# A change to a kernel

A Trainium2 kernel in Tile. Each change is traced through the code before it is run; then its result is given, and at the end why.

## The reference

~~~python
import math
import jax, jax.numpy as jnp
from jax import lax
import numpy as np
D_MODEL = 1024
BATCH = 1
SEQ = 1024
DEPTH = 1
CHUNK = 64
Q_BLOCK = 128
N_HEADS_A = 8
NOPE_DIM = 64
ROPE_DIM = 32
V_DIM_A = 64
Q_LORA = 384
KV_LORA = 256
N_HEADS_B = 8
HEAD_DIM_B = 64
WIDTH_A = N_HEADS_A * V_DIM_A
WIDTH_B = N_HEADS_B * HEAD_DIM_B
ROPE_THETA = 10000.0
EPS = 1e-6
SPLITS = (Q_LORA, KV_LORA, ROPE_DIM, WIDTH_A, WIDTH_B, WIDTH_B, WIDTH_B,
          N_HEADS_B, WIDTH_B, D_MODEL, D_MODEL)
D_IN = sum(SPLITS)
kernel_name = "hybrid_mla_fox_gated_block"
def rms_norm(x, w):
    xf = x.astype(jnp.float32)
    y = xf * lax.rsqrt(jnp.mean(xf * xf, axis=-1, keepdims=True) + EPS)
    return (y * w.astype(jnp.float32)).astype(x.dtype)
def rope_angles(positions):
    inv_freq = ROPE_THETA ** (-jnp.arange(0, ROPE_DIM, 2, dtype=jnp.float32) / ROPE_DIM)
    ang = positions.astype(jnp.float32)[..., None] * inv_freq
    return jnp.cos(ang), jnp.sin(ang)
def apply_rope(x, cos, sin):
    x1, x2 = jnp.split(x.astype(jnp.float32), 2, axis=-1)
    y = jnp.concatenate([x1 * cos - x2 * sin, x2 * cos + x1 * sin], axis=-1)
    return y.astype(x.dtype)
def chunk_causal_mask(lo, hi):
    qp = lo + jnp.arange(Q_BLOCK)
    kp = jnp.arange(hi)
    return (kp[None, :] // CHUNK) <= (qp[:, None] // CHUNK)
def mla_attention(q_nope, q_rope, k_nope, k_rope, v):
    seq = q_nope.shape[1]
    scale = 1.0 / math.sqrt(NOPE_DIM + ROPE_DIM)
    outs = []
    for i in range(seq // Q_BLOCK):
        lo, hi = i * Q_BLOCK, (i + 1) * Q_BLOCK
        s = (jnp.einsum('bqhd,bkhd->bhqk', q_nope[:, lo:hi], k_nope[:, :hi],
                        preferred_element_type=jnp.float32)
             + jnp.einsum('bqhr,bkr->bhqk', q_rope[:, lo:hi], k_rope[:, :hi],
                          preferred_element_type=jnp.float32)) * scale
        s = jnp.where(chunk_causal_mask(lo, hi), s, -jnp.inf)
        p = jax.nn.softmax(s, axis=-1).astype(v.dtype)
        outs.append(jnp.einsum('bhqk,bkhd->bqhd', p, v[:, :hi]))
    return jnp.concatenate(outs, axis=1)
def fox_attention(q, k, v, log_f):
    seq = q.shape[1]
    scale = 1.0 / math.sqrt(HEAD_DIM_B)
    cum = jnp.swapaxes(jnp.cumsum(log_f, axis=1), 1, 2)
    outs = []
    for i in range(seq // Q_BLOCK):
        lo, hi = i * Q_BLOCK, (i + 1) * Q_BLOCK
        s = jnp.einsum('bqhd,bkhd->bhqk', q[:, lo:hi], k[:, :hi],
                       preferred_element_type=jnp.float32) * scale
        s = s + (cum[:, :, lo:hi, None] - cum[:, :, None, :hi])
        qp = lo + jnp.arange(Q_BLOCK)
        kp = jnp.arange(hi)
        s = jnp.where(kp[None, :] <= qp[:, None], s, -jnp.inf)
        p = jax.nn.softmax(s, axis=-1).astype(v.dtype)
        outs.append(jnp.einsum('bhqk,bkhd->bqhd', p, v[:, :hi]))
    return jnp.concatenate(outs, axis=1)
def setup_inputs(seed: int = 0) -> dict:
    key = jax.random.key(seed)
    ks = jax.random.split(key, 24)
    f32 = jnp.float32
    nrm = lambda k, shape, s: jax.random.normal(k, shape, f32) * s
    gain = lambda k, n: 1.0 + 0.05 * jax.random.normal(k, (DEPTH, n), f32)
    x = jax.random.normal(ks[0], (BATCH, SEQ, D_MODEL), f32)
    c = jax.random.normal(ks[1], (BATCH, D_MODEL), f32)
    offset = jax.random.randint(ks[2], (BATCH, 1), 0, 4096, dtype=jnp.int32)
    positions = offset + jnp.arange(SEQ, dtype=jnp.int32)[None, :]
    return {
        "x": x,
        "c": c,
        "positions": positions,
        "w_ada": nrm(ks[3], (DEPTH, D_MODEL, 3 * D_MODEL), 0.5 * D_MODEL ** -0.5),
        "b_ada": nrm(ks[4], (DEPTH, 3 * D_MODEL), 0.02),
        "norm_w": gain(ks[5], D_MODEL),
        "w_in": nrm(ks[6], (DEPTH, D_MODEL, D_IN), D_MODEL ** -0.5),
        "b_f": jax.random.uniform(ks[7], (DEPTH, N_HEADS_B), f32, 1.0, 5.0),
        "q_lora_norm_w": gain(ks[8], Q_LORA),
        "kv_lora_norm_w": gain(ks[9], KV_LORA),
        "w_uq": nrm(ks[10], (DEPTH, Q_LORA, N_HEADS_A * (NOPE_DIM + ROPE_DIM)), Q_LORA ** -0.5),
        "w_ukv": nrm(ks[11], (DEPTH, KV_LORA, N_HEADS_A * (NOPE_DIM + V_DIM_A)), KV_LORA ** -0.5),
        "qn_nope_a": gain(ks[12], NOPE_DIM),
        "qn_rope_a": gain(ks[13], ROPE_DIM),
        "kn_nope_a": gain(ks[14], NOPE_DIM),
        "kn_rope_a": gain(ks[15], ROPE_DIM),
        "qn_b": gain(ks[16], HEAD_DIM_B),
        "kn_b": gain(ks[17], HEAD_DIM_B),
        "w_branch_a": nrm(ks[18], (DEPTH, WIDTH_A, D_MODEL), WIDTH_A ** -0.5),
        "w_branch_b": nrm(ks[19], (DEPTH, WIDTH_B, D_MODEL), WIDTH_B ** -0.5),
        "w_out": nrm(ks[20], (DEPTH, D_MODEL, D_MODEL), D_MODEL ** -0.5),
    }
def reference(x, c, positions, w_ada, b_ada, norm_w, w_in, b_f, q_lora_norm_w,
              kv_lora_norm_w, w_uq, w_ukv, qn_nope_a, qn_rope_a, kn_nope_a,
              kn_rope_a, qn_b, kn_b, w_branch_a, w_branch_b, w_out):
    B, S, _ = x.shape
    cos, sin = rope_angles(positions)
    split_points = np.cumsum(SPLITS)[:-1].tolist()
    for l in range(DEPTH):
        ada = c @ w_ada[l] + b_ada[l]
        shift, scale, gate = jnp.split(ada, 3, axis=-1)
        h = rms_norm(x, norm_w[l]) * (1.0 + scale[:, None, :]) + shift[:, None, :]
        proj = h @ w_in[l]
        (cq, ckv, k_rope, gate_a, q_b, k_b, v_b, f_b, gate_b,
         mg_a, mg_b) = jnp.split(proj, split_points, axis=-1)
        q = (rms_norm(cq, q_lora_norm_w[l]) @ w_uq[l]).reshape(B, S, N_HEADS_A, NOPE_DIM + ROPE_DIM)
        q_nope, q_rope = q[..., :NOPE_DIM], q[..., NOPE_DIM:]
        kv = (rms_norm(ckv, kv_lora_norm_w[l]) @ w_ukv[l]).reshape(B, S, N_HEADS_A, NOPE_DIM + V_DIM_A)
        k_nope, v_a = kv[..., :NOPE_DIM], kv[..., NOPE_DIM:]
        q_nope = rms_norm(q_nope, qn_nope_a[l])
        q_rope = apply_rope(rms_norm(q_rope, qn_rope_a[l]), cos[:, :, None, :], sin[:, :, None, :])
        k_nope = rms_norm(k_nope, kn_nope_a[l])
        k_rope = apply_rope(rms_norm(k_rope, kn_rope_a[l]), cos, sin)
        o_a = mla_attention(q_nope, q_rope, k_nope, k_rope, v_a).reshape(B, S, WIDTH_A)
        y_a = o_a * jax.nn.silu(gate_a)
        qb = rms_norm(q_b.reshape(B, S, N_HEADS_B, HEAD_DIM_B), qn_b[l])
        kb = rms_norm(k_b.reshape(B, S, N_HEADS_B, HEAD_DIM_B), kn_b[l])
        vb = v_b.reshape(B, S, N_HEADS_B, HEAD_DIM_B)
        log_f = jax.nn.log_sigmoid(f_b.astype(jnp.float32) + b_f[l].astype(jnp.float32))
        o_b = fox_attention(qb, kb, vb, log_f).reshape(B, S, WIDTH_B)
        y_b = o_b * jax.nn.silu(gate_b)
        merged = (jax.nn.sigmoid(mg_a) * (y_a @ w_branch_a[l])
                  + jax.nn.sigmoid(mg_b) * (y_b @ w_branch_b[l]))
        x = x + gate[:, None, :] * (merged @ w_out[l])
    return x
_drawn_inputs = setup_inputs
def setup_inputs(seed=0):
    import zlib
    import numpy as np
    out = dict(_drawn_inputs(seed))
    spreads = {}
    factors = {'b_ada': 5.072,
     'norm_w': 4.421,
     'q_lora_norm_w': 8.0,
     'kv_lora_norm_w': 8.0,
     'w_uq': 3.202,
     'qn_nope_a': 8.0,
     'qn_rope_a': 8.0,
     'kn_nope_a': 8.0,
     'kn_rope_a': 8.0,
     'qn_b': 8.0,
     'kn_b': 8.0}
    for name, (base, spread) in spreads.items():
        noise = np.random.default_rng([zlib.crc32(name.encode()), seed]).standard_normal(out[name].shape)
        drawn = base * np.exp(spread * noise) if base else spread * noise
        out[name] = __import__('jax').numpy.asarray(drawn.astype(out[name].dtype))
    for name, factor in factors.items():
        out[name] = (out[name] * factor).astype(out[name].dtype)
    return out
~~~

## The kernel

This version passes the check below. Parts that the changes do not touch are left out, as marked.

~~~python
from collections import deque
from contextlib import ExitStack
import numpy as np
import concourse.bass as bass
import concourse.bacc as bacc
import concourse.tile as tile
from concourse import mybir
from concourse.bass_utils import run_bass_kernel_spmd
F32 = mybir.dt.float32
F32R = mybir.dt.float32r
BF16 = mybir.dt.bfloat16
I32 = mybir.dt.int32
AF = mybir.ActivationFunctionType
ALU = mybir.AluOpType
AX = mybir.AxisListType
PSUM = bass.MemoryType.PSUM
P = 128
S = 1024
D = 1024
KT = 8
ST = 8
H = 8
EPS = 1e-6
NEG = -1.0e30
MAGIC = 12582912.0
def _two_pi_parts(bits=7, n=5):
    rest, out = 2.0 * np.pi, []
    for _ in range(n):
        e = np.floor(np.log2(rest))
        q = 2.0 ** (e - bits + 1)
        c = np.floor(rest / q) * q
        out.append(float(c))
        rest -= c
    return out
class Slots:
    def __init__(self, pool, prefix, count, width):
        self.prefix, self.width, self.n = prefix, width, 0
        self.free, self.held, self.pools = deque(), {}, {}
        self.add(pool, count)
    def add(self, pool, count):
        for _ in range(count):
            tag = f"{self.prefix}{len(self.pools)}"
            self.pools[tag] = pool
            self.free.append(tag)
    def get(self, shape, dtype, name):
# ... lines 46 to 50 left out
        t = self.pools[tag].tile([P, self.width], dtype, tag=tag, name=f"{name}_{tag}_{self.n}")[0:shape[0], 0:n]
# ... lines 52 to 57 left out
    def put(self, *tiles):
        for t in tiles:
            self.free.append(self.held.pop(id(t))[1])
class Net:
    STEP = 2550.0
    def __init__(self, ctx, tc, t):
        self.ctx, self.tc, self.nc, self.t = ctx, tc, tc.nc, t
        self.pe_time = 0.0
        self.fill_from = 0.0
    def rsqrt(self, ssq, n, count, tag):
        nc, pool = self.nc, self.sp
        v, y, a = (pool.tile([P, 32], F32, tag=f"rs_{q}", name=f"{q}_{tag}", bufs=2)[:, 0:n] for q in "vya")
        nc.vector.tensor_scalar(out=v, in0=ssq, scalar1=1.0 / count, scalar2=EPS, op0=ALU.mult, op1=ALU.add)
        nc.vector.tensor_scalar(out=y.bitcast(I32), in0=v.bitcast(I32), scalar1=-0.5, scalar2=float(0x5F3759DF),
                                op0=ALU.mult, op1=ALU.add)
        for _ in range(3):
            nc.vector.scalar_tensor_tensor(out=a, in0=y, scalar=-0.5, in1=y, op0=ALU.mult, op1=ALU.mult)
            nc.vector.tensor_tensor(out=a, in0=a, in1=v, op=ALU.mult)
            nc.vector.scalar_tensor_tensor(out=y, in0=a, scalar=1.5, in1=y, op0=ALU.add, op1=ALU.mult)
        return y
    def load_w(self, src, shape, name):
        raw = self.U.get(shape, F32, f"raw_{name}")
        self.nc.sync.dma_start(raw, src)
        return raw
# ... lines 82 to 99 left out
    def mm(self, out, l, r, start, stop):
        n = int(np.prod(r.shape[1:]))
        self.pe_time += max(4 * n / 2.4, 213.0) if r.dtype == F32 else n / 2.4 + 2
        self.nc.tensor.matmul(out, lhsT=l, rhs=r, start=start, stop=stop)
    def mm3(self, out, lh, ll, rh, rl, start, stop):
        self.mm(out, lh, rh, start, False)
        self.mm(out, lh, rl, False, False)
        self.mm(out, ll, rh, False, stop)
    def transpose(self, out, in_):
        self.pe_time += 107.0
        self.nc.tensor.transpose(out=out, in_=in_, identity=self.ident)
    def bank(self, tag, name):
        pool = self.ps2 if tag in "sng" else self.ps
        return pool.tile([P, 1024 if tag == "s" else 512], F32, tag=tag, bufs=self.bufs[tag], name=name)
    def fill_to(self, t):
        while self.fill is not None and self.pe_time < t and self.pe_time >= self.fill_from:
            r = next(self.fill, None)
            if r is None:
                self.fill = None
            elif r:
                self.fill_from = self.pe_time + (r if len(self.fbanks) == 1 else 0.0)
    def consts(self):
        nc, t, U = self.nc, self.t, self.U
        cp = self.cp
        self.ident = cp.tile([P, P], F32, name="ident")
        nc.sync.dma_start(self.ident, t["ident"])
        self.vec = cp.tile([P, t["vec"].shape[1]], F32, name="vec")
# ... lines 127 to 129 left out
        self.pos = cp.tile([P, ST], I32, name="pos")
        nc.sync.dma_start(self.pos, t["pos"])
        self.ones = cp.tile([P, 1], F32, name="ones")
# ... lines 133 to 146 left out
        self.b1 = cp.tile([P, KT], F32, name="b1")
        nc.vector.tensor_scalar(out=self.b1, in0=self.b_scale, scalar1=1.0, scalar2=None, op0=ALU.add)
        self.vqa = cp.tile([P, 1], F32, name="vqa")
# ... lines 150 to 152 left out
        self.vqb = cp.tile([P, 1], F32, name="vqb")
        nc.vector.tensor_scalar(out=self.vqb, in0=self.vqb_raw, scalar1=0.125, scalar2=None, op0=ALU.mult)
        self.identb = cp.tile([P, P], BF16, name="identb")
        self.maskb = cp.tile([P, P], BF16, name="maskb")
# ... lines 157 to 204 left out
    GROUPS = ((0, 2), (2, 4), (4, 6), (6, 8))
    def phase0(self):
# ... lines 207 to 213 left out
        def load(kt):
            wada[kt] = [U.get([P, 4, 256], F32, f"wada{kt}{e}") for e in range(2)]
            for e in range(2):
                nc.sync.dma_start(wada[kt][e], t["w_ada"][kt][:, 4 * e:4 * e + 4])
            if kt % 2 == 0:
                gi = kt // 2
                cqw.append(self.load_w(t["w_cq"][:, kt:kt + 2], [P, 2, 384], f"cq{gi}"))
        for kt in range(4):
            load(kt)
        ssq = self.sp.tile([P, ST], F32, name="xssq")
        rs = {}
        def square(st):
            junk = Hs.get([P, 512], F32, f"junk{st}")
            nc.scalar.activation(junk.bitcast(BF16), xs[st], AF.Square, accum_out=ssq[:, st:st + 1])
            Hs.put(junk)
        def scale(pair):
            a, b = pair
            r = self.rsqrt(ssq[:, a:b + 1], 2, D, f"x{a}")
            nc.gpsimd.tensor_scalar(out=xs[a], in0=xs[a], scalar1=r[:, 0:1], scalar2=0.0, op0=ALU.mult, op1=ALU.add)
            nc.vector.tensor_scalar(out=xs[b], in0=xs[b], scalar1=r[:, 1:2], scalar2=None, op0=ALU.mult)
        def warm(n, src):
            for _ in range(n):
                self.transpose(self.warm_bank[:, 0:P], src[:, 0:P])
        pts = {}
        def turn(st):
            if st % 2 == 0:
                pt = self.bank("s", f"xt{st}")
                halves = [pt[:, 0:512], pt[:, 512:1024]]
            else:
                halves = [self.bank("t", f"xt{st}_{j}") for j in range(2)]
            for k in range(KT):
                self.transpose(halves[k // 4][:, (k % 4) * P:(k % 4 + 1) * P], xs[st][:, k * P:(k + 1) * P])
            pts[st] = halves
            U.put(xs[st])
        def evac(st, engines):
            cols = slice(st * P, (st + 1) * P)
            for j, e in enumerate(engines):
                src = pts[st][j].rearrange("p (k c) -> p k c", k=4)
                (nc.scalar.copy if e == "a" else nc.vector.tensor_copy)(xT[:, 4 * j:4 * j + 4, cols], src)
        parts, gss, pas = {}, {}, {}
        col = lambda rc: self.c_col[:, rc:rc + 1]
        def shares(kt):
            return ((0, 1, 2, 3, 4), (), (), (5, 6, 7)) if kt == 0 else ((0, 1, 2), (), (), (3, 4, 5, 6, 7)) if kt == 1 else (((0, 1), (2, 3, 4, 5), (7,), (6,)) if kt % 2 else ((0, 1), (2, 3, 4, 5), (7,), (6,)))
        def ada_v(kt):
            w, acc = wada[kt], parts[kt][:, 0]
            for i, rc in enumerate(shares(kt)[0]):
                x = w[rc // 4][:, rc % 4]
                if i == 0:
                    nc.vector.tensor_scalar(out=acc, in0=x, scalar1=col(rc), scalar2=None, op0=ALU.mult)
                else:
                    nc.vector.scalar_tensor_tensor(out=acc, in0=x, scalar=col(rc), in1=acc, op0=ALU.mult, op1=ALU.add)
# ... lines 265 to 279 left out
        def ada_p(kt, j):
            w = wada[kt]
            for i, rc in enumerate(shares(kt)[3]):
                self.mm(pas[kt, j], w[rc // 4][:, rc % 4, j * P:(j + 1) * P], col(rc).broadcast_to([P, 64]), i == 0, False)
        def ada_p2(kt):
            for j in range(2):
                pas[kt, j] = self.bank("t", f"pada{kt}_{j}")[:, 0:64]
                ada_p(kt, j)
        def ada_sum(kt):
# ... lines 289 to 303 left out
            gss[kt] = gs = self.sp.tile([P, 2], F32, tag="gs", bufs=3, name=f"gs{kt}")
# ... lines 305 to 310 left out
        def modulate(kt):
            gs = gss.pop(kt)
            nc.vector.tensor_scalar(out=xT[:, kt], in0=xT[:, kt], scalar1=gs[:, 1:2], scalar2=gs[:, 0:1],
                                    op0=ALU.mult, op1=ALU.add)
            nc.scalar.copy(hi[:, kt], xT[:, kt])
        def low(kt):
            nc.vector.tensor_tensor(out=lo[:, kt], in0=xT[:, kt], in1=hi[:, kt].bitcast(F32), op=ALU.subtract)
# ... lines 318 to 385 left out
    def lat_evac(self, src, n, st, lat):
        nc = self.nc
        if st % 4 == 0:
            self.lssq[lat] = self.sp.tile([P, 4], F32, tag=f"{lat}ssq", bufs=2, name=f"{lat}ssq{st}")
            self.lraw[lat], self.ltiles[lat] = [], []
        per = 1024 // n
        if st % 4 % per == 0:
            self.ltiles[lat].append(self.U.get([P, per, n], F32, f"{lat}raw{st}"))
        raw = self.ltiles[lat][-1][:, st % 4 % per]
        self.lraw[lat].append(raw)
        nc.scalar.copy(raw, src)
        nc.scalar.activation(src, raw, AF.Square, accum_out=self.lssq[lat][:, st % 4:st % 4 + 1])
    def lat_scale(self, n, g, lat):
        nc = self.nc
        r = self.rsqrt(self.lssq[lat], 4, n, f"{lat}{g}")
        for i, raw in enumerate(self.lraw[lat]):
            nc.gpsimd.tensor_scalar(out=raw, in0=raw, scalar1=r[:, i:i + 1], scalar2=0.0, op0=ALU.mult, op1=ALU.add)
        self.lready[lat, g] = self.lraw[lat], self.ltiles[lat]
# ... lines 404 to 417 left out
    def latents(self):
# ... lines 419 to 428 left out
        kvw = []
        for i, (a, b) in enumerate(((0, 3), (3, 6), (6, 8))):
            kvw.append((a, b, self.load_w(t["w_ckv"][:, a:b], [P, b - a, 296], f"ckv{i}")))
        self.kr = self.sp.tile([P, ST, 32], F32, name="kr_raw")
        self.z = self.sp.tile([P, H, ST], F32, name="z")
        def cq(st, o):
            sl = slice(st * P, (st + 1) * P)
            for kt in range(KT):
                wh, wl = self.cqw[kt // 2]
                self.mm3(o, hi[:, kt, sl], lo[:, kt, sl], wh[:, kt % 2], wl[:, kt % 2], kt == 0, kt == KT - 1)
        def ckv(st, o):
            sl = slice(st * P, (st + 1) * P)
            for a, b, (wh, wl) in kvs:
                for kt in range(a, b):
                    self.mm3(o, hi[:, kt, sl], lo[:, kt, sl], wh[:, kt - a], wl[:, kt - a], kt == 0, kt == KT - 1)
        def ckv_evac(st, o):
            nc.scalar.copy(self.kr[:, st], o[:, 256:288])
            nc.vector.tensor_tensor(out=self.z[:, :, st], in0=o[:, 288:296], in1=self.bf_row, op=ALU.add)
            self.lat_evac(o[:, 0:256], 256, st, "ckv")
# ... lines 448 to 456 left out
        cq(6, cq67[:, 0:384])
        kvs = [(a, b, self.split(w, f"ckv{i}")) for i, (a, b, w) in enumerate(kvw)]
        cq(7, cq67[:, 512:896])
        for pair in self.cqw:
# ... lines 461 to 467 left out
        def ckv1(st):
            if st % 2 == 0:
                accs[st // 2] = self.bank("s", f"ckv{st // 2}")
            ckv(st, accs[st // 2][:, st % 2 * 512:st % 2 * 512 + 296])
        def kev(st):
            ckv_evac(st, accs[st // 2][:, st % 2 * 512:])
# ... lines 474 to 501 left out
        for _, _, pair in kvs:
            U.put(*pair)
        self.uq = [self.split(w, f"uq{i}", scale=self.lq) for i, w in enumerate(uq)]
        kev(6)
        kev(7)
# ... lines 507 to 511 left out
    def krope(self):
# ... lines 513 to 516 left out
        ssq = sp.tile([P, ST], F32, name="kr_ssq")
# ... lines 518 to 527 left out
    def forget(self):
# ... lines 529 to 558 left out
        off = self.sp.tile([n, 1], F32, name="fg_off")
# ... lines 560 to 573 left out
    def g2q(self, sp):
        nc, U = self.nc, self.U
        cqh, cql = self.lat["cq"]
        ssq = self.sp.tile([P, 48], F32, tag="qssq", bufs=1, name=f"qssq{sp}")
        s2 = self.sp.tile([P, 32], F32, tag="qss2", bufs=1, name=f"qss2{sp}")
# ... lines 579 to 602 left out
        for e in range(2):
# ... lines 604 to 612 left out
            C = self.tab_q[0][:, st].unsqueeze(1).broadcast_to([P, H, 32])
# ... lines 614 to 621 left out
    def store(self, *items):
        for dst, src, slot in self.pending:
            self.nc.sync.dma_start(dst, src)
            slot[0].put(slot[1])
        self.pending = items
    def g2k(self, sp):
        nc, U = self.nc, self.U
        ckh, ckl = self.lat["ckv"]
        ssq = self.sp.tile([P, 16], F32, tag="kssq", bufs=1, name=f"kssq{sp}")
# ... lines 631 to 662 left out
    def g1b(self, hook):
        nc, t, U, Hs = self.nc, self.t, self.U, self.Hs
        w = {}
        def load(ci):
            if ci < 6:
                w[ci] = [self.load_w(t["w_b"][ci, :, 4 * e:4 * e + 4], [P, 4, 256], f"b{ci}_{e}") for e in range(2)]
        load(0)
        yield False
        w[0] = [self.split(x, f"b0_{e}") for e, x in enumerate(w[0])]
        yield False
        self.rows = []
        for ci in range(6):
            kind, half = ci // 2, ci % 2
            for sp in range(4):
# ... lines 677 to 689 left out
                for i in range(2):
                    st = 2 * sp + i
                    sl = slice(st * P, (st + 1) * P)
                    for kt in range(KT):
                        wh, wl = w[ci][kt // 4]
                        for e, (a, b) in enumerate(((self.hT_hi, wh), (self.hT_hi, wl), (self.hT_lo, wh))):
                            self.mm(acc[:, i * 256:(i + 1) * 256], a[:, kt, sl], b[:, kt % 4],
                                    kt == 0 and e == 0, kt == KT - 1 and e == 2)
# ... lines 698 to 706 left out
                else:
# ... lines 708 to 711 left out
                    if sp == 0:
                        ssq = self.sp.tile([P, 32], F32, tag="bssq", bufs=2, name=f"bssq{ci}")
# ... lines 714 to 718 left out
                    if sp == 3:
                        r = self.rsqrt(ssq, 32, 64, f"b{ci}_{sp}")
                        dst = (self.qb_d, self.kb_d)[kind]
                        items = []
                        for j, o in enumerate(outs):
                            nc.vector.tensor_tensor(out=o, in0=o, op=ALU.mult,
                                                    in1=r[:, 8 * j:8 * j + 8].unsqueeze(2).broadcast_to([P, 8, 64]))
# ... lines 726 to 735 left out
    def store_b(self, *items):
        for dst, src, slot in self.pending_b:
            self.nc.sync.dma_start(dst, src)
            slot[0].put(slot[1])
        self.pending_b = items
    def gate_row(self, ch):
# ... lines 742 to 752 left out
        if ch == 0:
            self.gcol = self.sp.tile([P, 8], F32, name="gcol")
# ... lines 755 to 768 left out
    def fbank(self, name):
        self.fturn += 1
        return self.bank(self.fbanks[self.fturn % len(self.fbanks)], name)
    def fillers(self):
# ... lines 773 to 776 left out
        def load(k):
            if k < len(chunks):
                kind, c = chunks[k]
                src = t["w_t"][c] if kind == "t" else t["w_br"][kind, c]
                w[k] = self.load_w(src, [P, KT, P], f"f{k}")
        def units(k):
            kind, c = chunks[k]
            return [("t", c, 0, sh) for sh in range(2)] if kind == "t" else [
                (kind, 2 * c + e, e, sh) for e in range(2) for sh in range(2)]
        def load_mg(u):
            if u[0] != "t":
                br, dt, _, sh = u
                mg[br, dt, sh] = m = Hs.get([P, 512], F32, f"mg{br}{dt}{sh}")
                nc.sync.dma_start(m, self.mg_d[8 * br + dt][:, sh * 512:(sh + 1) * 512])
        todo = [(k, u) for k in range(len(chunks)) for u in units(k)]
        def first():
            if 0 in w:
                w[0] = self.split(w[0], "f0")
            else:
                load(0)
        low, mA = [], {}
        yield from self.g1b(first)
        for pos, (k, u) in enumerate(todo):
            kind, c, e, sh = u
            for x in self.rows:
# ... lines 802 to 819 left out
            else:
                ops = []
                for kk in range(4):
                    yh, yl = self.y[4 * kind + kk]
                    ops += [(a[:, 4 * e + kk], b[:, sl]) for a, b in ((wh, yh), (wh, yl), (wl, yh))]
            for i, (a, b) in enumerate(ops):
                self.mm(acc, a, b, i == 0, i == len(ops) - 1)
                if i < len(ops) - 1:
# ... lines 828 to 854 left out
                        nc.vector.tensor_tensor(out=self.hT_lo[x], in0=mA[c1][:, x[2]], in1=self.hT_hi[x].bitcast(F32),
                                                op=ALU.subtract)
                        if s1:
                            U.put(mA.pop(c1))
                Hs.put(m)
            if last:
                U.put(*w.pop(k))
                if kind == "t" and k + 1 < len(chunks) and chunks[k + 1][0] != "t":
                    self.store_b()
                if kind == 0 and c == 7:
                    for kk in range(4):
                        U.put(*self.y[kk])
                    self.w_out_load(0)
            if kind == 1 and sh == 1 and c in (2, 3, 4, 5):
                self.w_out_split(0, c - 2)
            yield 1300. if kind == "t" and c < 8 else 1000.
    def w_out_load(self, c):
        self.wo[c] = [self.load_w(self.t["w_out"][c, k], [P, 2, 512], f"wo{c}{k}") for k in range(4)]
    def w_out_split(self, c, k):
        self.wo[c][k] = self.split(self.wo[c][k], f"wo{c}{k}", engine=self.nc.gpsimd)
    def load_y(self, br, k):
        self.y[4 * br + k] = self.load_w((self.ya_d if br == 0 else self.yb_d)[k], [P, S], f"y{br}{k}")
    def split_y(self, br, k):
        self.y[4 * br + k] = self.split(self.y[4 * br + k], f"y{br}{k}")
    def prep_a(self, n):
        nc, U = self.nc, self.U
        h = self.seq[n][1]
        spec = (("q", self.qa_d, self.vqa), ("k", self.ka_d, self.vka))
        srcs = []
        for nm, dram, vec in spec:
            src = U.get([P, ST, P], F32, f"{nm}s{n}")
            nc.sync.dma_start(src[:, :, 0:96], dram[:, :, h].rearrange("s p d -> p s d"))
            srcs.append(src)
        yield
        ops = []
        for (nm, dram, vec), src in zip(spec, srcs):
            hi, lo = U.get([P, S], F32R, f"{nm}1_{n}"), U.get([P, S], F32R, f"{nm}2_{n}")
            ops += [hi, lo]
            for g in range(2):
                pt = self.bank("t", f"{nm}t{n}{g}")
                for i in range(4):
                    self.transpose(pt[0:96, i * P:(i + 1) * P], src[:, g * 4 + i, 0:96])
                x = (slice(0, 96), slice(g * 512, (g + 1) * 512))
                nc.scalar.activation(hi[x], pt[0:96], AF.Copy, scale=vec[0:96])
                nc.vector.scalar_tensor_tensor(out=lo[x], in0=pt[0:96], scalar=vec[0:96], in1=hi[x].bitcast(F32),
                                               op0=ALU.mult, op1=ALU.subtract)
                if g == 1:
                    U.put(src)
                if (nm, g) == ("k", 1):
                    self.qk[n] = ops
                    qh, ql, kh, kl = (x[0:96] for x in ops)
                    self.passes[n] = [(qh, kh), (qh, kl), (ql, kh)]
                yield
    def prep_b(self, n):
        nc, U = self.nc, self.U
        h = self.seq[n][1]
        cols = slice(h * 64, h * 64 + P)
        x1, x2 = {}, {}
        def load(nm, dram):
            src = U.get([P, ST, P], F32, f"{nm}s{n}")
            nc.sync.dma_start(src, dram[:, :, cols].rearrange("s p d -> p s d"))
            return src
        def operands(nm, bias):
            for e in range(2):
                x1[nm, e] = U.get([P, S], F32R, f"{nm}1_{n + e}")
                x2[nm, e] = U.get([P, S], F32R, f"{nm}2_{n + e}")
                nc.sync.dma_start(x2[nm, e][64:68].bitcast(F32), bias[h + e])
        def group(nm, src, vec, g):
            pt = self.bank("t", f"{nm}t{n}{g}")
            for i in range(4):
                self.transpose(pt[:, i * P:(i + 1) * P], src[:, g * 4 + i])
            sl = slice(g * 512, (g + 1) * 512)
            own = (slice(0, 64), slice(64, 128))
            for e in range(2):
                nc.scalar.activation(x1[nm, e][own[e], sl], pt[own[e]], AF.Copy, scale=vec[own[e]])
            for e in range(2):
                hi = x1[nm, e][own[e], sl].bitcast(F32)
                lo, again = (x2[nm, e][0:64, sl], x1[nm, e][own[1 - e], sl])[::1 if nm == "q" else -1]
                nc.vector.scalar_tensor_tensor(out=lo, in0=pt[own[e]], scalar=vec[own[e]], in1=hi,
                                               op0=ALU.mult, op1=ALU.subtract)
                nc.gpsimd.tensor_scalar(out=again, in0=hi, scalar1=1.0, scalar2=0.0, op0=ALU.mult, op1=ALU.add)
            if g == 1:
                U.put(src)
        src = load("q", self.qb_d)
        yield
        operands("q", self.bq_d)
        group("q", src, self.vqb, 0)
        yield
        group("q", src, self.vqb, 1)
        yield
        src = load("k", self.kb_d)
        yield
        operands("k", self.bk_d)
        group("k", src, self.vkb, 0)
        for e in range(2):
            ops = (x1["q", e], x1["k", e], x2["q", e], x2["k", e])
            self.qk[n + e] = ops
            self.passes[n + e] = [(ops[0], ops[1]), (ops[2][0:68], ops[3][0:68])]
        yield
        group("k", src, self.vkb, 1)
        yield
    def load_v(self, n):
        br, h = self.seq[n]
        v = self.v[n] = self.U.get([P, ST, P], F32R, f"v{n}")
        self.nc.sync.dma_start(v.bitcast(F32), (self.va_d if br == "a" else self.vb_d)[:, :, h].rearrange("s p d -> p s d"))
    def scores(self, n, i):
        nc, pa = self.nc, self.sp
        br = self.seq[n][0]
        passes = self.passes[n]
        w = (i + 1) * P
        s = self.bank("n" if i < 4 else "s", f"s{n}_{i}")
        n0 = w if w <= 512 else (w // 2 + 127) // 128 * 128
        base = 0 if w <= 512 else 512 - n0
        segs = [(0, n0), (n0, w)][:1 if w <= 512 else 2]
        ql = slice(i * P, (i + 1) * P)
        for pi, (qq, kk) in enumerate(passes):
            for a, b in segs:
                last = pi == len(passes) - 1 and not (br == "b" and b == w)
                self.mm(s[:, base + a:base + b], qq[:, ql], kk[:, a:b], pi == 0, last)
        if i == 7:
            self.U.put(*self.qk.pop(n))
        sv = s[:, base:base + w]
        if br == "b":
            self.mm(sv[:, w - P:w], self.identb, self.maskb, False, True)
        else:
            nc.vector.memset(sv[0:64, w - 64:w], NEG)
        nm = pa.tile([P, 1], F32, tag="nm", bufs=4, name=f"nm{n}_{i}")
        nc.vector.tensor_reduce(out=nm, in_=sv, axis=AX.X, op=ALU.max, negate=True)
        p = self.Hs.get([P, 512], F32, f"p{n}_{i}") if i < 4 else self.U.get([P, S], F32, f"p{n}_{i}")
        self.p[n, i] = p
        def finish():
            sm = pa.tile([P, 1], F32, tag="sm", bufs=4, name=f"sm{n}_{i}")
            nc.scalar.activation(p[:, 0:w], sv, AF.Exp, bias=nm, accum_out=sm)
            yield
            rs = pa.tile([P, 1], F32, tag="rs", bufs=4, name=f"rs{n}_{i}")
            nc.vector.reciprocal(rs, sm)
            nc.gpsimd.tensor_scalar(out=p[:, 0:w], in0=p[:, 0:w], scalar1=rs, scalar2=0.0, op0=ALU.mult, op1=ALU.add)
            yield
        return finish()
    def turn(self, n, g, j):
        nc, pa = self.nc, self.sp
        i0 = max(j - 4 * g, 0)
        c0 = i0 * P
        pt = self.bank("t", f"pt{n}_{g}{j}")
        for i in range(i0, 4):
            self.transpose(pt[:, i * P:(i + 1) * P], self.p[n, 4 * g + i][:, j * P:(j + 1) * P])
        if j >= 4 * g:
            (self.U if g else self.Hs).put(self.p.pop((n, j)))
        pp = self.U.get([P, 2, 512], F32R, f"pp{n}_{g}{j}")
        ph, pl = pp[:, 0], pp[:, 1]
        nc.scalar.copy(ph[:, c0:], pt[:, c0:])
        nc.vector.tensor_tensor(out=pl[:, c0:], in0=pt[:, c0:], in1=ph[:, c0:].bitcast(F32), op=ALU.subtract)
        def product():
            v = self.v[n]
            if j == 0:
                self.o = self.bank("o", f"o{n}_{g}")
            o = self.o
            self.U.put(pp)
            if j < 4 * g + 3:
                self.mm(o[:, c0:], v[:, j], ph[:, c0:], j == 0, False)
                self.mm(o[0:64, c0:], v[:, j, 0:64], pl[:, c0:], False, False)
                return
            self.mm(o[0:64, c0:], v[:, j, 0:64], pl[:, c0:], False, False)
            self.mm(o[:, c0:], v[:, j], ph[:, c0:], False, True)
            if g:
                self.U.put(v)
            tmp = self.Hs.get([P, 512], F32, f"otmp{n}_{g}")
            nc.scalar.copy(tmp[0:64], o[64:128])
            if n % 2 == 0 and g == 0:
                self.opair = self.U.get([P, S], F32, f"op{n}")
            r0 = (n % 2) * 64
            sl = slice(g * 512, (g + 1) * 512)
            op = self.opair[:, sl]
            nc.vector.tensor_tensor(out=op[r0:r0 + 64], in0=o[0:64], in1=tmp[0:64], op=ALU.add)
            self.Hs.put(tmp)
            if n % 2 == 1:
                br, h = self.seq[n]
                gate = self.gates[n // 2]
                if n < 15:
                    nc.gpsimd.tensor_tensor(out=op, in0=op, in1=gate[:, sl], op=ALU.mult)
                    nc.sync.dma_start((self.ya_d if br == "a" else self.yb_d)[h // 2, :, sl], op)
                    if g:
                        self.U.put(self.opair, gate)
                elif g == 0:
                    nc.gpsimd.tensor_tensor(out=op, in0=op, in1=gate[:, sl], op=ALU.mult)
                else:
                    nc.vector.tensor_tensor(out=op, in0=op, in1=gate[:, sl], op=ALU.mult)
                    self.y[7] = hi, lo = self.U.get([P, S], F32R, "yhi7"), self.U.get([P, S], F32R, "ylo7")
                    for e in range(2):
                        sl = slice(512 * e, 512 * e + 512)
                        op = self.opair[:, sl]
                        nc.scalar.copy(hi[:, sl], op)
                        nc.vector.tensor_tensor(out=lo[:, sl], in0=op, in1=hi[:, sl].bitcast(F32), op=ALU.subtract)
                    self.U.put(self.opair, gate)
        return product
    def attention(self):
        N = len(self.seq)
        preps = {n: self.prep_a(n) for n in range(8)} | {n: self.prep_b(n) for n in range(8, N, 2)}
        parts = {}
        for n in range(2, 8):
            for k in (0, 1, 4, 6, 11):
                parts[n - 2, k] = n
        for n in range(8, N, 2):
            for at in ((n - 2, 0), (n - 2, 4), (n - 2, 6), (n - 2, 8), (n - 2, 11), (n - 1, 1)):
                parts[at] = n
        finish, queue = None, []
        next(preps[0])
        self.fill_to(self.pe_time + 6000)
        next(preps[1])
        self.load_v(0)
        self.fill_to(self.pe_time + 1000)
        for _ in range(4):
            self.fill_to(self.pe_time + 1500)
            next(preps[0])
        for i in range(6):
            if i == 3:
                self.load_v(1)
            if i == 4:
                while not self.g1b_done:
                    next(self.fill)
                self.fbanks = "fg"
            if finish:
                next(finish)
            f = self.scores(0, i)
            if finish:
                next(finish)
            finish = f
            if i < 4:
                next(preps[1])
            self.fill_to(self.pe_time + 1500)
        due = self.pe_time
        ahead = {0: (0, 6), 2: (0, 7), 3: (1, 0), 5: (1, 1), 7: (1, 2), 9: (1, 3), 8: (1, 4), 10: (1, 5)}
        for n in range(N):
            for k in range(12):
                g, j = (0, k) if k < 4 else (1, k - 4)
                due += self.STEP
                pr = self.turn(n, g, j)
                if (n, k) in parts:
                    next(preps[parts[n, k]])
                last, finish = finish, None
                if last:
                    next(last)
                if k in ahead and n + ahead[k][0] < N:
                    finish = self.scores(n + ahead[k][0], ahead[k][1])
                if last:
                    next(last)
                if k == 2 and 0 < n < N - 1:
                    self.load_v(n + 1)
                for at, call, a in self.extra:
                    if at == (n, k):
                        call(*a)
                self.fill_to(due - 600)
                if k not in (1, 5):
                    while queue:
                        queue.pop(0)()
                self.fill_to(due)
                queue.append(pr)
        queue.pop(0)()
    def output(self):
        nc, t, Hs, U = self.nc, self.t, self.Hs, self.U
        gbc = U.get([P, D], F32, "gbc")
        nc.sync.dma_start(gbc, self.gate_d.broadcast_to([P, D]))
        xt = {}
        def load(u):
            c, st = divmod(u, ST)
            xt[u] = Hs.get([P, 512], F32, f"xo{u}")
            nc.sync.dma_start(xt[u], t["x"][st * P:(st + 1) * P, c * 512:(c + 1) * 512])
        for u in range(3):
            load(u)
        for u in range(2 * ST):
            c, st = divmod(u, ST)
            if u + 3 < 2 * ST:
                load(u + 3)
            if c == 0 and 2 <= st < 6:
                self.w_out_split(1, st - 2)
            sl, cs = slice(st * P, (st + 1) * P), slice(c * 512, (c + 1) * 512)
            acc = self.bank("ttof"[u % 4], f"out{u}")
            for k in range(KT):
                wh, wl = self.wo[c][k // 2]
                self.mm3(acc, self.hT_hi[:, k, sl], self.hT_lo[:, k, sl], wh[:, k % 2], wl[:, k % 2], k == 0, k == KT - 1)
            ot = Hs.get([P, 512], F32, f"ot{u}")
            nc.vector.tensor_tensor(out=ot, in0=acc, in1=gbc[:, cs], op=ALU.mult)
            nc.vector.tensor_tensor(out=ot, in0=ot, in1=xt[u], op=ALU.add)
            nc.sync.dma_start(t["out"][st * P:(st + 1) * P, cs], ot)
            Hs.put(ot, xt.pop(u))
    def build(self):
        ctx, tc, t = self.ctx, self.tc, self.t
        dp = ctx.enter_context(tc.tile_pool(name="dr", bufs=1, space=bass.MemoryType.DRAM))
        self.qa_d = dp.tile([ST, P, H, 96], F32, name="qa_d")
        self.ka_d = dp.tile([ST, P, H, 96], F32, name="ka_d")
        self.va_d = dp.tile([ST, P, H, P], F32, name="va_d")
        self.qb_d = dp.tile([ST, P, 512], F32, name="qb_d")
        self.kb_d = dp.tile([ST, P, 512], F32, name="kb_d")
        self.vb_d = dp.tile([ST, P, H, P], F32, name="vb_d")
        self.bq_d = dp.tile([H, 4, S], F32, name="bq_d")
        self.bk_d = dp.tile([H, 4, S], F32, name="bk_d")
        self.gate_d = dp.tile([1, D], F32, name="gate_d")
        self.ya_d = dp.tile([4, P, S], F32, name="ya_d")
        self.yb_d = dp.tile([4, P, S], F32, name="yb_d")
        self.mg_d = dp.tile([16, P, S], F32, name="mg_d")
        self.ps = ctx.enter_context(tc.tile_pool(name="ps", bufs=1, space=PSUM))
        self.bufs = {"s": 2, "t": 2, "o": 1, "f": 1, "n": 1, "g": 1}
        self.cp = self.sp = ctx.enter_context(tc.tile_pool(name="small", bufs=1))
        hp = ctx.enter_context(tc.tile_pool(name="hp", bufs=1))
        self.hT_hi = hp.tile([P, KT, S], F32R, name="hT_hi")
        self.hT_lo = hp.tile([P, KT, S], F32R, name="hT_lo")
        self.U = Slots(hp, "u", 21, 1024)
        self.Hs = Slots(hp, "h", 11, 512)
        self.fill = None
        self.fbanks, self.fturn, self.g1b_done = "fo", 0, False
        self.pending, self.pending_b = (), ()
        self.seq = [("a", h) for h in range(H)] + [("b", h) for h in range(H)]
        self.passes, self.qk, self.v, self.p, self.gates, self.y, self.wo = {}, {}, {}, {}, {}, {}, {}
        self.extra = []
        for k in range(2):
            self.extra += [((14, 1), self.load_y, (0, k)), ((14, 3), self.split_y, (0, k)),
                           ((14, 4), self.load_y, (0, 2 + k)), ((14, 6 + k), self.split_y, (0, 2 + k)),
                           ((15, 4), self.load_y, (1, k)), ((15, 7 + k), self.split_y, (1, k))]
        self.extra += [((15, 10), self.load_y, (1, 2)), ((15, 11), self.split_y, (1, 2))]
        with tc.manual_schedule():
            with tc.tile_pool(name="ps2a", bufs=1, space=PSUM) as self.ps2:
                self.consts()
                with tc.tile_pool(name="xp", bufs=1) as xp:
                    self.xT = xp.tile([P, KT, S], F32, name="xT")
                    self.phase0()
                self.U.add(ctx.enter_context(tc.tile_pool(name="up", bufs=1)), 8)
                self.latents()
                fg = self.forget()
                next(fg)
                self.krope()
                next(fg)
                for sp in range(4):
                    self.g2q(sp)
                    if sp < 3:
                        self.fill_to(self.pe_time + 8000)
                        next(fg)
                for hi, lo in self.uq + list(zip(*self.lat["cq"])):
                    self.U.put(hi, lo)
                uk = [self.load_w(t["w_ukv"][:, :, i * 512:(i + 1) * 512], [P, 2, 512], f"ukv{i}") for i in range(2)]
                self.fill_to(self.pe_time + 5000)
                self.store()
                self.Hs.put(self.tabs[0])
                self.uk = [self.split(w, f"ukv{i}", scale=self.lkv) for i, w in enumerate(uk)]
                self.fill_to(self.pe_time + 6000)
                next(fg, None)
                for sp in range(4):
                    self.g2k(sp)
                    self.fill_to(self.pe_time + 6500)
                self.store()
                for hi, lo in self.uk + list(zip(*self.lat["ckv"])):
                    self.U.put(hi, lo)
            self.ps2 = ctx.enter_context(tc.tile_pool(name="ps2b", bufs=1, space=PSUM))
            self.bufs["s"] = 1
            self.attention()
            self.fbanks, self.fill_from = "fgott", 0.0
            for _ in self.fill or ():
                pass
            for kk in range(4, 8):
                self.U.put(*self.y[kk])
            self.w_out_load(1)
            self.output()
def _chunks(w, kt):
    return np.ascontiguousarray(w.reshape(kt, P, w.shape[1]).transpose(1, 0, 2))
def layout(i):
    a = {k: np.asarray(v) for k, v in i.items()}
    f = np.float32
    w_in = a["w_in"][0]
    o = {}
    o["x"] = np.ascontiguousarray(a["x"][0])
    wa = a["w_ada"][0].reshape(8, P, 3, 8, P)
    o["w_ada"] = np.ascontiguousarray(wa[:, :, 0:2].transpose(3, 1, 0, 2, 4).reshape(8, P, 8, 256))
    o["w_gate"] = np.ascontiguousarray(
        a["w_ada"][0].reshape(8, P, 3072)[:, :, 2048:].reshape(8, P, 8, P).transpose(2, 1, 0, 3))
    b = a["b_ada"][0]
    vec = np.ones((P, 57), f)
    vec[:, 0:8] = a["c"][0].reshape(8, P).T
    vec[:, 8:16] = a["norm_w"][0].reshape(8, P).T
    vec[:, 16:24] = b[0:1024].reshape(8, P).T
    vec[:, 24:32] = b[1024:2048].reshape(8, P).T
    vec[:, 32:35] = a["q_lora_norm_w"][0].reshape(3, P).T
    vec[:, 35:37] = a["kv_lora_norm_w"][0].reshape(2, P).T
    vec[0:64, 37] = a["qn_nope_a"][0]
    vec[0:64, 38] = a["kn_nope_a"][0]
    vec[0:64, 39] = vec[64:, 39] = a["qn_b"][0]
    vec[0:64, 40] = vec[64:, 40] = a["kn_b"][0]
    vec[:, 41:49] = a["b_f"][0][None, :]
    vec[:, 49:57] = b[2048:].reshape(8, P).T
    o["vec"] = vec
    o["pos"] = np.ascontiguousarray(a["positions"][0].reshape(8, P).T)
    inv = np.power(np.float32(10000), -np.arange(0, 32, 2, dtype=f) / np.float32(32)).astype(f)
    misc = np.empty((P, 208), f)
    misc[:, 0:16] = inv
    misc[:, 16:48] = a["qn_rope_a"][0]
    misc[:, 48:80] = a["kn_rope_a"][0]
    misc[:, 80:208] = np.where(np.tril(np.ones((P, P), bool)), f(0), f(NEG))
    o["misc"] = misc
    o["ident"] = np.eye(P, dtype=f)
    r = np.arange(64)
    o["tri"] = ((r[:, None] // 8 == r[None, :] // 8) & (r[:, None] % 8 < r[None, :] % 8)).astype(f)
    o["w_cq"] = _chunks(w_in[:, 0:384], 8)
    o["w_ckv"] = _chunks(np.concatenate([w_in[:, 384:672], w_in[:, 2720:2728]], 1), 8)
    o["w_b"] = np.stack([_chunks(w_in[:, 1184 + 256 * c:1184 + 256 * (c + 1)], 8) for c in range(6)])
    t_cols = [672 + 128 * c for c in range(4)] + [2728 + 128 * c for c in range(4)] + [3240 + 128 * c for c in range(16)]
    o["w_t"] = np.stack([_chunks(w_in[:, c:c + 128], 8) for c in t_cols])
    o["w_uq"] = _chunks(a["w_uq"][0], 3)
    ukv = a["w_ukv"][0].reshape(256, 8, 128)
    o["w_ukv"] = _chunks(np.concatenate([ukv[:, :, 0:64].reshape(256, 512), ukv[:, :, 64:].reshape(256, 512)], 1), 2)
    o["w_br"] = np.stack([np.stack([
        np.concatenate([_chunks(a[n][0][:, 128 * d:128 * (d + 1)], 4) for d in (2 * e, 2 * e + 1)], 1)
        for e in range(4)]) for n in ("w_branch_a", "w_branch_b")])
    o["w_out"] = np.stack([np.stack([_chunks(a["w_out"][0][256 * k:256 * (k + 1), 512 * c:512 * (c + 1)], 2)
                                     for k in range(4)]) for c in range(2)])
    return o
def build(nc, arrays):
    t = {k: nc.dram_tensor(f"in_{k}", v.shape, mybir.dt.from_np(v.dtype), kind="ExternalInput").ap()
         for k, v in arrays.items()}
    t["out"] = nc.dram_tensor("out_0_dram", (S, D), F32, kind="ExternalOutput").ap()
    with tile.TileContext(nc) as tc, ExitStack() as ctx:
        Net(ctx, tc, t).build()
def kernel(**inputs):
    arrays = layout(inputs)
    nc = bacc.Bacc("TRN2", target_bir_lowering=False, num_devices=1)
    build(nc, arrays)
    r = run_bass_kernel_spmd(nc, [{f"in_{k}": v for k, v in arrays.items()}], core_ids=[0])
    return np.asarray(r.results[0]["out_0_dram"]).reshape(1, S, D)
~~~

## The check

Each version is built for the chip and then run in the instruction-level simulator with its race detector on. The run must end, and the outputs must be finite and agree with the reference within bounds. A version can fail by a data race, a semaphore race, a deadlock, NaN or inf, wrong values, a read of memory that it has not written, or a refusal by the build. The simulator fills memory that was never written with NaN and refuses most reads of bytes that still belong to an earlier tile. Tile gives a tile its slot at its first write; tiles of one tag take their slots in the order in which the code first writes them, while other ready work may be reordered; a deadlock over slots is found when the kernel is built. The race detector takes semaphore waits and drains, with what follows from them, as order. Queue order serves between TensorE's matmuls and transposes, except in the row-tile case below; on another engine it does not order a compute instruction's write after an earlier compute instruction's read, whatever the distance. It also counts as data races, when nothing orders them, two engines on one PSUM bank and 32-partition quadrant, reads included; two matmuls from different row tiles of one tiling mode into one bank and quadrant; and two Pool instructions in which different Q7 cores both read or both write the same 16 partitions, the cores being counted from each operand's start partition. A wait on an engine's compute instruction covers its earlier compute instructions. Most reads of SBUF or PSUM bytes last written under another tensor's name are refused, padding included.

## Change 1, to the kernel above

~~~diff
--- before.py
+++ after.py
@@ -1052,10 +1052,10 @@
         preps = {n: self.prep_a(n) for n in range(8)} | {n: self.prep_b(n) for n in range(8, N, 2)}
         parts = {}
         for n in range(2, 8):
-            for k in (0, 1, 4, 6, 11):
+            for k in (0, 3, 6, 8, 10):
                 parts[n - 2, k] = n
         for n in range(8, N, 2):
-            for at in ((n - 2, 0), (n - 2, 4), (n - 2, 6), (n - 2, 8), (n - 2, 11), (n - 1, 1)):
+            for at in ((n - 2, 0), (n - 2, 3), (n - 2, 5), (n - 2, 6), (n - 2, 10), (n - 1, 3)):
                 parts[at] = n
         finish, queue = None, []
         next(preps[0])
@@ -1066,10 +1066,10 @@
         for _ in range(4):
             self.fill_to(self.pe_time + 1500)
             next(preps[0])
-        for i in range(6):
-            if i == 3:
+        for c, i in enumerate((0, 4, 1, 5, 2, 6, 3)):
+            if c == 3:
                 self.load_v(1)
-            if i == 4:
+            if c == 4:
                 while not self.g1b_done:
                     next(self.fill)
                 self.fbanks = "fg"
@@ -1079,11 +1079,11 @@
             if finish:
                 next(finish)
             finish = f
-            if i < 4:
+            if c < 4:
                 next(preps[1])
             self.fill_to(self.pe_time + 1500)
         due = self.pe_time
-        ahead = {0: (0, 6), 2: (0, 7), 3: (1, 0), 5: (1, 1), 7: (1, 2), 9: (1, 3), 8: (1, 4), 10: (1, 5)}
+        ahead = {1: (0, 7), 2: (1, 0), 4: (1, 1), 6: (1, 2), 8: (1, 3), 7: (1, 4), 9: (1, 5), 11: (1, 6)}
         for n in range(N):
             for k in range(12):
                 g, j = (0, k) if k < 4 else (1, k - 4)
~~~

### Trace

1. Hunks in order, facts only.
- Hunk 1a: the prep_a parts for heads 2..7 move from k = 0,1,4,6,11 to 0,3,6,8,10 of head n-2. This touches U slots and the "t" banks.
- Hunk 1b: the prep_b parts move to (n-2; 0,3,5,6,10) and (n-1,3).
- Hunk 2: the opening loop runs seven scores of head 0, in the order i = 0,4,1,5,2,6,3. `load_v(1)` and the `g1b_done` drain now hang on the count c. This touches banks "n" and "s", and p tiles in Hs (i < 4) and U (i >= 4).
- Hunk 3: `next(preps[1])` follows c < 4. `ahead` becomes 1:(0,7), 2:(1,0), 4:(1,1), 6:(1,2), 7:(1,4), 8:(1,3), 9:(1,5), 11:(1,6).

2. Hunk 1a: does prep_a get enough steps before its operands are read? Its yields are one after the loads and one after each of q0, q1, k0, k1, so five in all. Five entries are given, and the fifth, at (n-2,10), runs k1. There `self.passes[n]` is set before the yield. The first reader is `scores(n,0)`, issued at (n-1,2). The pass list exists by then, so this closes.

3. Hunk 1b: prep_b has six yields: load q, q group 0, q group 1, load k, operands plus k group 0, k group 1. The entries run these at (n-2,0), 3, 5, 6, 10 and (n-1,3). `scores(n,0)` at (n-1,2) reads q columns 0:128 and k columns 0:128, both from group 0, which is written at (n-2,10). `scores(n,1)` comes at k=4. The first score over column 512 is i=4, at (n-1,7), after (n-1,3). For the odd head n+1, the first score is later still, at (n,2). At k=3 the part is advanced before any score of that step. No read precedes its write here.

4. Hunk 2, operands: `preps[0]` has had its load step and then four more, so its five parts are complete before the loop. At c=1, `scores(0,4)` has w=640 and reads keys 0:640, already written. `preps[1]` gets one step, then four at c=0..3, making five; `scores(1,0)` comes at (0,2). The operands of both heads are in place.

5. Hunk 2, banks: `scores(0,4)` takes tag "s" (`"n" if i < 4 else "s"`), now before the g1b drain. For w=640, n0 = (320+127)//128*128 = 384 and base = 128. The segments 128:512 and 512:768 each stay inside one bank. Width 768 (i=5) gives n0=384 and base=128, and 896 (i=6) gives n0=512 and base=0, so these fit too. g1b's choice of bank is left out. Tags are separate tiles, and nothing in the printed lines makes "s" unavailable.

6. Hunk 2, slots: p[0,4] is now taken from U at c=1 and p[0,5] at c=3, while g1b may still hold its weights, and p[0,6] comes at c=5. The parts of `get` that decide on an empty deque, and g1b's output tiles, are left out. The U total of 29 cannot be compared against the need, so nothing is concluded from it.

7. Hunk 2, the finish pipeline. `scores` returns `finish()`, a generator whose body has not started. The first writer of p is inside it: `nc.scalar.activation(p[:, 0:w], sv, AF.Exp, ...)`. The scale by `rs` follows after its first yield. Trips by hand:
- c=0, i=0: finish is None; f0 becomes pending.
- c=1, i=4: f0 gets its first next (Exp of p[0,0]); scores 4; f0 gets its second (scaling); f4 is pending.
- c=2, i=1: f4 completes; f1 is pending.
- c=5, i=6: f2 completes; f6 is pending.
- c=6, i=3: f6 completes; `scores(0,3)` issues; `finish = f` leaves f3 pending and unstarted.
After the loop comes only `due = self.pe_time`, so p[0,3] has had neither Exp nor scaling.

8. What is the first step of the main loop? At n=0, k=0: g=0, j=0. The order is `pr = self.turn(n, g, j)`, then any part, then `last, finish = finish, None` and `next(last)`. Within `turn`, i0 = max(0-0,0) = 0, and the loop `for i in range(i0, 4)` issues `self.transpose(pt[:, i * P:(i + 1) * P], self.p[n, 4 * g + i][:, j * P:(j + 1) * P])` for i = 0,1,2,3. At i=3 it reads p[0,3][:, 0:128]. The tile object exists, since `self.p[n, i] = p` ran inside `scores`, so no KeyError hides it. Its Exp is traced only later in the same step.

9. Could the scheduler put the Exp first? Dependencies follow the order in which the code writes instructions. The transpose precedes the Exp, so it becomes an earlier reader rather than a dependent of that write. Everything here is under `tc.manual_schedule()` as well. Could some other write cover those bytes? `scores` puts nothing into p: its memset goes to sv and its reduce to nm. `Hs.get` hands out a fresh tile with its own name. Whatever lies in that h slot belongs to an earlier tile. In the old order f5 was left pending; p[0,5] is first read at k=4, after it completes in step k=0. The new order loses exactly that margin.

10. Hunk 3, steady state, for the same pattern. For head n+1, i=3 is scored at (n,8) and completed at (n,9), before the turn at (n+1,0). i=6 is scored at (n,11) and completed at (n+1,0), after a turn that reads only p 0..3. i=7 is scored at k=1 and completed at k=2, before the turn at k=4 that reads p 4..7. At k=7 and k=8, i=4 then i=3 each complete one step later. At k=0 of head 0, f3 completes only after the turn, one turn too late. Later heads are sound; only the prologue fails.

11. Weighing: the read of p[0,3] before its first write is fixed by the code order, so it is met on every schedule. It comes ahead of any wrong number or NaN in the output. The simulator would refuse it as bytes never written under that tile or still another tile's, if this read is among those that it refuses. A refusal or stall while building, from a tile that has no slot at its read or from a shortage of U slots, remains possible but rests on unseen lines. The forecast is a read of unwritten or stale memory by the transposes at n=0, k=0.

Verdict before the run: it reads memory that it has not written, or goes out of bounds (chance of passing: 3 in 100).

### Result

The version gave wrong values.

~~~text
output 0 (1, 1024, 1024): relative error 9.626e+00 (under 2e-2 is asked for); farthest at (0, 510, 882): 3929.656005859375 for -3.1831536293029785
~~~

## Trying a fix

Steps 7 and 8 found the fault. Row 510 of the message lies in query block 3, rows 384 to 511, whose p[0,3] is transposed at n=0, k=0 before its Exp. The finite 3929.656 instead of -3.183 suggests likely stale bytes rather than NaN.

~~~diff
--- before.py
+++ after.py
@@ -1067,5 +1067,5 @@
             self.fill_to(self.pe_time + 1500)
             next(preps[0])
-        for c, i in enumerate((0, 4, 1, 5, 2, 6, 3)):
+        for c, i in enumerate((0, 4, 1, 5, 2, 3, 6)):
             if c == 3:
                 self.load_v(1)
~~~

Now p[0,3] gets Exp and scaling at c=6, before the first turn. Only p[0,6] stays pending; it completes at k=0 as in later heads, and is first read at k=4. Bank "n" is read by the Exp of block 2 before block 3 is scored. One Hs slot is taken a trip earlier, one U slot a trip later. The small risk is a slot shortage in left-out filler lines, or a second error hidden behind the wrong rows. Chance of passing: 90 in 100.

The patched version passed the check.

The run confirms that completing block 3 before the first turn is enough; the patched version was not run on a chip. The patch cures the fault and adds no extra order. The loop still runs seven scores, interleaved except that the narrow blocks 2 and 3 now follow each other and block 6 ends it. The new `parts` entries and the new `ahead` passed only together with it. What the slot held remains a guess at left-out lines.

## Why change 1 failed

The deciding rule is that a value must be traced before its reader, because Tile orders a later write after an earlier read. The order is in the program, so a chip would also transpose what the slot held before the Exp (not run).

Before the change the loop ended with block 5 pending. It completed at k=0, and its first reader is the turn at k=4, so one pending item did no harm.

The trace in hindsight. Steps 7 and 8 found the cause and their trips recount correctly. The error is in step 11. Step 9 said "Whatever lies in that h slot belongs to an earlier tile", and step 11 turned this into a refusal: "The simulator would refuse".

That assumed that this read is among those the simulator refuses. The printed code fixes the early read, the affected rows and the affected key block. It does not fix what the slot held. The forecast should have given weight to wrong values.

Step 11's other possibilities, a missing slot at the read and a U shortage, did not occur: the version was built and ran to its end. Step 3 is wrong in one place: it puts group 0 of both operands at (n-2,10), but only k's group 0 is written there, and q's is written at (n-2,3). Both still come before `scores(n,0)`, so its conclusion stands. Steps 2, 4, 5 and 10 hold against the code, and the patched version passed with the lines they cover unchanged but for the last two trips.

To carry over. When a software-pipelined prologue is reordered, list which item is still pending at its end and check that the first main step does not read that item before advancing it. An early read, here by the transposes, may show as wrong values rather than a refusal.
